# A change to a kernel

A Trainium2 kernel in raw Bass. Each change is traced through the code before it is run; then its result is given, and at the end why.

## The inputs

From the reference program:

~~~python
D_MODEL = 1024
BATCH = 1
SEQ = 512
DEPTH = 2
CHUNK = 64
MEM_LEN = 256
SGU_BLOCK = 128
A_GROUPS = 4
A_WIDTH = D_MODEL // 2
A_GROUP_DIM = A_WIDTH // A_GROUPS
POOL_WINDOWS = (2, 4, 8, 16)
B_WIDTH = D_MODEL // 2
B_GROUP_DIM = B_WIDTH // len(POOL_WINDOWS)
C_WIDTH = D_MODEL
CONV_K = 3
XATTN_HEADS = 4
XATTN_HEAD_DIM = D_MODEL // XATTN_HEADS
D_FF = ((8 * D_MODEL // 3 + 127) // 128) * 128
FFN_CONV_K = 3
LN_EPS = 1e-5
DEEPNORM_ALPHA = (2 * DEPTH) ** 0.25
DEEPNORM_BETA = (8 * DEPTH) ** -0.25
N_EVEN = (DEPTH + 1) // 2
N_ODD = DEPTH // 2
DEPTH_2 = 1
HEAD_DIM = 64
D_RWKV = 512
D_ATT = 512
D_MIX = D_RWKV + D_ATT
N_RWKV_HEADS = D_RWKV // HEAD_DIM
N_ATT_HEADS = D_ATT // HEAD_DIM
LORA_W = 64
LORA_A = 64
N_LEFT_CHUNKS = 8
BAND = (N_LEFT_CHUNKS + 1) * CHUNK
REL_CLIP = 128
N_REL = CHUNK + REL_CLIP
RMS_EPS = 1e-6
GN_EPS = 64e-5
D_SHIFT = 4 * D_RWKV + LORA_W + LORA_A
D_IN = D_SHIFT + 4 * D_ATT
_drawn_inputs = setup_inputs
def setup_inputs(seed=0):
    out = dict(first_inputs(seed))
    for name, value in second_inputs(seed + 1).items():
        if name != "x":
            out[name + "_2"] = value
    return out
def setup_inputs(seed=0):
    import zlib
    import numpy as np
    out = dict(_drawn_inputs(seed))
    spreads = {}
    factors = {'sgu_ln_g': 7.416,
     'sgu_ln_b': 8.0,
     'sgu_b': 2.964,
     'ffn_conv_b': 8.0,
     'b_ada_2': 4.616,
     'w2_2': 5.457,
     'k_k_2': 39.01,
     'k_a_2': 6.187,
     'lnx_g_2': 4.535,
     'lnx_b_2': 26.996,
     'q_norm_g_2': 8.0,
     'k_norm_g_2': 8.0,
     'rel_bias_2': 6.832}
    for name, (base, spread) in spreads.items():
        noise = np.random.default_rng([zlib.crc32(name.encode()), seed]).standard_normal(out[name].shape)
        drawn = base * np.exp(spread * noise) if base else spread * noise
        out[name] = jnp.asarray(drawn.astype(out[name].dtype))
    for name, factor in factors.items():
        out[name] = (out[name] * factor).astype(out[name].dtype)
    return out
~~~

## The kernel

This version passes the check below. Parts that the changes do not touch are left out, as marked.

~~~python
from contextlib import ExitStack
import concourse.bass as bass
from concourse import mybir
F = mybir.dt.float32
FR = mybir.dt.float32r
ALU = mybir.AluOpType
ACT = mybir.ActivationFunctionType
AX = mybir.AxisListType
P = 128
D = 1024
T = 512
DFF = 2816
ALPHA = 4.0 ** 0.25
NR = 4
NH = 5
# ... lines 16 to 27 left out
        self.sem, self.step, self.engine, self.latest = sem, step, engine, latest
        self.counted, self.values, self.n = counted, {}, 0
    def up(self, *names):
        self.n += self.step
        for name in names:
            self.values[name] = self.n
        self.latest[self.engine] = (self.sem, self.n)
        return self.sem, self.step
    def at(self, name):
        return self.sem, 1 if self.counted is None else self.counted[name]
# ... lines 38 to 40 left out
        self.idle, self.holder, self.place, self.former = list(range(8)), {}, {}, {}
# ... lines 42 to 45 left out
    def back(self, *names):
        self.idle += [self.place[name] for name in names]
    def tile(self, name):
        return self.tiles[self.place[name]]
# ... lines 50 to 54 left out
    def empties(self, name, sig, *events):
        got = sig.up(*events)
        self.values[name] = (sig.sem, sig.n)
        return got
def build(nc, I, out):
    with ExitStack() as ctx:
        def sb(name, shape, dt=F):
            return ctx.enter_context(nc.sbuf_tensor(name, shape, dt))
# ... lines 63 to 68 stand in the diff
        CST = sb("CST", [P, 144])
        VEC = sb("VEC", [P, 384])
        SM = sb("SM", [P, 256])
        with ExitStack() as operands:
            XH, XL = [operands.enter_context(nc.sbuf_tensor(name, [P, 8, T], FR)) for name in ("XH", "XL")]
            WH, WL = [[operands.enter_context(nc.sbuf_tensor(f"{name}{i}", [P, 2, 512], FR)) for i in range(NH)]
                      for name in ("WH", "WL")]
            MH, ML = [operands.enter_context(nc.sbuf_tensor(name, [P, 8, 256], FR)) for name in ("MH", "ML")]
        YH, YL = sb("YH", [P, 8, T]), sb("YL", [P, 8, T])
        VH, VL = [[sb(f"{name}{i}", [P, 2, 512]) for i in range(NH)] for name in ("VH", "VL")]
        LAST = sb("LAST", [P, 4096])
        PS = [ctx.enter_context(nc.psum_tensor(f"ps{i}", [P, 512], F)) for i in range(8)]
        d_x = nc.dram_tensor("spill_x", (P, 4096), F, kind="Internal").ap()
        d_g = nc.dram_tensor("spill_g", (P, 2048), F, kind="Internal").ap()
# ... lines 83 to 88 stand in the diff
                sems[name] = ctx.enter_context(nc.semaphore(name))
            return sems[name]
        blank, counted = Blank(), None
        for engines in (None, nc):
            latest, sigs = {}, {}
            def sig(name, engine, step=1):
                if name not in sigs:
# ... lines 96 to 103 stand in the diff
                counted = ({k: s.values for k, s in sigs.items()}, ps.values)
            else:
                block = ctx.enter_context(nc.Block())
                block.tensor(runs[0])
                block.vector(runs[1])
# ... lines 109 to 116 stand in the diff
    stats = SM[:, 64:112].rearrange("p (t j s) -> p t j s", t=4, j=2)
    mv = SM[:, 112:120].rearrange("p (t s) -> p t s", s=2)
    vr, rs = SM[:, 120:124], SM[:, 124:128]
    def big(off, n, a=None):
        v = BIG[:, off:off + n]
        return v if a is None else v.rearrange("p (a b) -> p a b", a=a)
    def late(off, n, a=None):
        v = LATE[:, off:off + n] if off < 4096 else LAST[:, off - 4096:off - 4096 + n]
        return v if a is None else v.rearrange("p (a b) -> p a b", a=a)
# ... lines 126 to 132 left out
    chunks, first = [], {}
    def w_cols(w, k0, pieces):
        v = w[k0:k0 + 256, :].rearrange("(k p) n -> p k n", p=P)
        at, got = 0, []
# ... lines 137 to 141 left out
        first[stage] = len(chunks)
# ... lines 143 to 145 left out
        first[stage] = len(chunks)
# ... lines 147 to 157 left out
    def pair(q):
        return min(2, 11 - 2 * q)
    def w_fast(l):
        first["ffn", l] = len(chunks)
        w = I["ffn_w_down"][l]
# ... lines 163 to 177 stand in the diff
            for b, c0 in enumerate((512, 1024, 0)):
# ... lines 179 to 231 left out
    gemm, turn = sig("gemm", "PE"), sig("turn", "PE")
    x_hi, x_lo = sig("x_hi", "A"), sig("x_lo", "V")
# ... lines 234 to 237 left out
    rel_in, rel_out, early_in = [sig(n, "dma", 16) for n in ("rel_in", "rel_out", "early_in")]
    ada_in = [sig(f"ada_in{i}", "dma", 16) for i in range(4)]
    kv_out = sig("kv_out", "A")
    start_v = sig("start_v", "V")
    ln_v, ln_g = sig("ln_v", "V"), sig("ln_g", "G")
    mix_pe, mix_a, mix_v, mix_g = sig("mix_pe", "PE"), sig("mix_a", "A"), sig("mix_v", "V"), sig("mix_g", "G")
    xa_pe, xa_a, xa_v = sig("xa_pe", "PE"), sig("xa_a", "A"), sig("xa_v", "V")
# ... lines 245 to 253 stand in the diff
            i = made["hi"]
            w = chunks[i][1]
            e.wait_ge(*w_in[raw_of[i]].at(i))
            if before(half_of, i) is not None:
                e.wait_ge(*gemm.at(("used", before(half_of, i))))
            if half_of[i] > 2 and i >= n_out2:
                e.wait_ge(*x_lo.at(("y2", 7)))
            e.activation(halves_of(i)[0][:, :, 0:w], raw(i)[:, :, 0:w], ACT.Copy).then_inc(*w_hi.up(i))
            made["hi"] += 1
    def lo_to(e, n):
        while made["lo"] < min(n, n_chunks):
# ... lines 265 to 268 left out
            e.tensor_tensor(wl[:, :, 0:w], raw(i)[:, :, 0:w], wh[:, :, 0:w].bitcast(F),
                            ALU.subtract).then_inc(*w_lo.up(i))
            made["lo"] += 1
    def load_to(e, n):
        while made["w"] < min(n, n_chunks):
            i = made["w"]
# ... lines 275 to 282 stand in the diff
                else:
                    to = raw(i)[:, at[0]:at[1], 0:w] if type(at) is tuple else raw(i)[:, :, at:at + w]
                e.dma_start(to, src).then_inc(*w_in[raw_of[i]].up(i))
            made["w"] += 1
    def mm3(e, o, lh, ll, rh, rl, start, stop):
        e.matmul(o, lh, rh, start=start, stop=False)
        e.matmul(o, lh, rl, start=False, stop=False)
        return e.matmul(o, ll, rh, start=False, stop=stop)
    def xa_x(kt, t):
        return XH[:, kt, 128 * t:128 * t + 128], XL[:, kt, 128 * t:128 * t + 128]
    def gemm_t(e, stage, nm, ntok=T, side=None, ready=None, order=(0, 1, 2, 3)):
        i0 = first[stage]
        bs = [ps.take((stage, m)) for m in range(nm)]
        for c in range(4):
            i = i0 + c
            wh, wl = halves_of(i)
            e.wait_ge(*w_lo.at(i))
            for m in range(nm):
                if c == 0:
                    for w in ps.vacant((stage, m)):
                        e.wait_ge(*w)
                for k in range(2):
                    kt = 2 * c + k
                    if ready and m == 0:
                        e.wait_ge(*ready(kt))
                    ms = slice(128 * m, 128 * m + 128)
                    r = mm3(e, bs[m][:, 0:ntok], wh[:, k, ms], wl[:, k, ms], XH[:, kt, 0:ntok], XL[:, kt, 0:ntok],
                            kt == 0, kt == 7)
                    if kt == 7:
                        r.then_inc(*gemm.up((stage, m), *[("used", i)] * (m == nm - 1)))
                    elif m == nm - 1 and k == 1:
                        r.then_inc(*gemm.up(("used", i)))
                if side and m == 1:
                    side()
            if side:
                side()
        ps.back(*[(stage, m) for m in order[:nm]])
    def gemm_c(e, stage, nm, side=None, per=2, each=iter(())):
# ... lines 321 to 368 left out
    def keys_act(e, l, *parts):
        for n in parts:
            hi_to(e, first["kvk", l, n] + 1)
            e.wait_ge(*gemm.at(("kvk", l, n)))
            e.activation(KT[:, n, :], ps.tile(("kvk", l, n))[:, 0:256], ACT.Copy).then_inc(
# ... lines 374 to 382 stand in the diff
                *ps.empties(("kvv", l, n, t), kv_out, ("v", l, n, t)))
    def gemm_late(e, stage, nm, turned, order=(0, 1, 2, 3), fill=None):
        i0 = first[stage]
# ... lines 386 to 415 left out
        i0 = first[stage]
        bs = [ps.take((stage, t)) for t in range(nt)]
        cut = nc4 - 4 if final else nc4
        def part(c, t):
            i = i0 + c
            wh, wl = halves_of(i)
            if t == 0:
                e.wait_ge(*w_lo.at(i))
            if c == 0:
                for w in ps.vacant((stage, t)):
                    e.wait_ge(*w)
            for k in range(2):
                kt = 2 * c + k
                if ready and t == 0:
                    e.wait_ge(*ready(kt))
                xh, xl = xs(kt, t)
                r = mm3(e, bs[t][:, :], xh, xl, wh[:, k, :], wl[:, k, :], kt == 0, kt == 2 * nc4 - 1)
            if c == nc4 - 1:
                r.then_inc(*gemm.up((stage, t), *[("used", i)] * (t == nt - 1)))
            elif t == nt - 1:
                r.then_inc(*gemm.up(("used", i)))
# ... lines 437 to 450 left out
    def turn_pe(e, n, t, src=None, halves=(0, 1)):
# ... lines 452 to 460 left out
    def turn_act(e, n, t, hi=XH, halves=(0, 1)):
# ... lines 462 to 465 left out
    def turn_dve(e, n, t, hi=XH, lo=XL, halves=(0, 1)):
# ... lines 467 to 472 left out
    KT, VT = late(0, 2048, 8), late(2048, 2048, 2)
# ... lines 474 to 543 left out
        e.tensor_copy(rp[:, 319:384], rp[:, 318:319].broadcast_to([8, 65])).then_inc(*start_v.up("rel"))
# ... lines 545 to 547 left out
        at = {
            "fcw0": I["ffn_conv_w"][0].rearrange("k (m c) -> (k m) c", c=P),
            "fcw1": I["ffn_conv_w"][1].rearrange("k (m c) -> (k m) c", c=P),
            "ccw": I["c_conv_w"][0].rearrange("k (m c) -> (k m) c", c=P),
            "fcb0": wide(I["ffn_conv_b"][0:1]), "fcb1": wide(I["ffn_conv_b"][1:2]),
            "rk": I["r_k_2"][0].rearrange("(a b) c -> a (b c)", b=2),
        }
        for name, src in (("psc", "pool_scale"), ("mu", "mu_shift_2"), ("w0", "w0_2"), ("a0", "a0_2"), ("kk", "k_k_2"),
                          ("ka", "k_a_2"), ("lxg", "lnx_g_2"), ("lxb", "lnx_b_2"), ("ng", "norm_g_2"), ("c", "c_2"),
                          ("ba", "b_ada_2")):
            at[name] = wide(I[src])
        got = []
# ... lines 560 to 577 left out
        for dst, src in vec_rows():
# ... lines 579 to 770 left out
    def ab_pool(e):
# ... lines 772 to 778 left out
        e.dma_start(lb, I["sgu_ln_b"][0].partition_broadcast(P)).then_inc(*mixw_in.up("mixw"))
# ... lines 780 to 785 stand in the diff
    def c_pe(e, turned):
# ... lines 787 to 812 left out
    def c_dve(e, turned):
# ... lines 814 to 842 left out
        for j in range(8):
            e.wait_ge(*x_hi.at(("c", j)))
# ... lines 845 to 851 stand in the diff
        if l == 0:
# ... lines 853 to 871 left out
        def turns(h):
            for mt in range(2):
                b = ps.take(("pt", l, h, mt))
                for w in ps.vacant(("pt", l, h, mt)):
                    e.wait_ge(*w)
                e.wait_ge(*xa_v.at(("p", l, h)))
                for t in range(4):
                    r = e.transpose(b[:, 128 * t:128 * t + 128], Pm[h % 3][:, t, 128 * mt:128 * mt + 128], ident)
                r.then_inc(*xa_pe.up(("pt", l, h, mt)))
                ps.back(("pt", l, h, mt))
        def values(h):
            for d in range(2):
                b = ps.take(("pv", l, h, d))
# ... lines 885 to 894 stand in the diff
        scores(1)
# ... lines 896 to 905 left out
    def cross_act(e, l, turned):
# ... lines 907 to 924 left out
        def scores(h):
            i = h % 3
            for tp in range(2):
# ... lines 928 to 931 left out
                for t in (2 * tp, 2 * tp + 1):
                    r = e.activation(Pm[i][:, t, :], v[:, t % 2, :], ACT.Exp, scale=0.0625, bias=mx[:, i, t:t + 1],
                                     accum_out=sm[:, i, t:t + 1])
                    if t % 2:
                        r.then_inc(*ps.empties(("s", l, h, tp), xa_a, ("e", l, h, tp)))
                    else:
                        r.then_inc(*xa_a.up())
        def turns(h):
            for mt in range(2):
# ... lines 941 to 959 stand in the diff
            if h < 3:
# ... lines 961 to 966 stand in the diff
        for b in range(2):
            lo_to(e, first["q", l, b] + 4 + NH)
        def scores(h):
# ... lines 970 to 982 left out
            for t in range(4):
                e.tensor_scalar(Pm[i][:, t, :], Pm[i][:, t, :], sm[:, i, t:t + 1], None,
                                ALU.mult).then_inc(*xa_v.up(("p", l, h)))
        def values(h):
            for d in range(2):
# ... lines 988 to 999 stand in the diff
    acc, one = SCR[:, 2056:2568], SM[:, 56:57]
# ... lines 1001 to 1053 left out
    hT = big(0, 11264, 22)
    gp = [SCR[:, 514 * i:514 * i + 514] for i in range(2)]
    gc = [SCR[:, 1028 + 512 * i:1540 + 512 * i] for i in range(2)]
    def up_pe(e, l, turned):
        side = side_slots(ada_step_pe(e)) if l else None
        if l == 0:
# ... lines 1060 to 1066 stand in the diff
            hi_to(e, first["kvk", 1, 1] + 1)
        turn_act(e, turned, 2)
        turn_act(e, turned, 3)
# ... lines 1070 to 1078 stand in the diff
                gelu_act(e, l, nb, i)
# ... lines 1080 to 1093 stand in the diff
        e.wait_ge(*ffn_v.at(("edge", l, i)))
        if nb:
            e.wait_ge(*ffn_v.at(("h", l, j - 2)))
        e.activation(gp[i][:, 2:514], ps.tile(key)[:, :], ACT.Copy).then_inc(*ps.empties(key, ffn_a, ("g", l, j)))
# ... lines 1098 to 1101 left out
    def up_dve(e, l, turned):
        side = side_slots(ada_step_dve(e))
        for i in range(2):
            e.wait_ge(*xa_a.at(("e", l, 3, 1)))
            e.memset(gp[i][:, 0:2], 0.0).then_inc(*ffn_v.up(("edge", l, i)))
        if l == 0:
            lo_to(e, first["kvk", 1, 1] + 1)
# ... lines 1109 to 1118 stand in the diff
                if l:
                    side()
            if nb < 10:
                lo_to(e, first["up", l, nb] + 4 + NH)
                for i in range(2):
# ... lines 1124 to 1135 stand in the diff
        j, c, g = 2 * nb + i, gc[i], gp[i]
        e.wait_ge(*ffn_a.at(("g", l, j)))
        e.tensor_scalar(c, g[:, 2:514], vec(f"fcw{l}", 44 + j), None, ALU.mult).then_inc(*ffn_v.up())
        e.wait_ge(*latest["V"])
# ... lines 1140 to 1144 left out
    def gated_dve(e, l, nb, i):
        j = 2 * nb + i
        e.wait_ge(*ffn_a.at(("gelu", l, j)))
        e.tensor_tensor(hT[:, j, :], gc[i], ps.tile((("up", l, nb), i))[:, :], ALU.mult).then_inc(
# ... lines 1149 to 1166 stand in the diff
        if name == "A":
            return hT[:, k, :]
        if name == "B":
            return ring[k % 2]
# ... lines 1171 to 1177 stand in the diff
        if name in "AB":
            return x
        if name in "CD":
            return x[:, 0:256 * pair(k)].rearrange("p (k n) -> p k n", n=256)
# ... lines 1182 to 1286 stand in the diff
            return mm3(e, ps.tile(key)[:, :], xh, xl, wh[:, k, :], wl[:, k, :], start, stop)
        for s, (name, k) in enumerate(ITEMS[0:22]):
            e.wait_ge(*w_lo.at(i0 + s))
# ... lines 1290 to 1342 left out
        for u in range(2):
            for q in range(2, 6):
                last(q, u)
# ... lines 1346 to 1368 stand in the diff
        for t in range(2):
# ... lines 1370 to 1380 left out
    def down_dve(e, l):
        n, i0 = ("ffn", l), first["ffn", l]
        limit = n_in2 if l else n_chunks
        def x(t, j):
            return XR[:, t, 512 * j:512 * j + 512]
        def stats_of(t, j):
            e.bn_stats(stats[:, t, j, :], x(t, j)).then_inc(*ln_v.up((n, t, j, "stats")))
        def scaled(t, j, src):
            return e.scalar_tensor_tensor(out=x(t, j), in0=x(t, j), scalar=ALPHA, in1=src, op0=ALU.mult, op1=ALU.add)
        def add(p, t, j):
            key = ("down", l, p, t % 2)
            e.tensor_tensor(x(t, j), x(t, j), ps.tile(key)[:, :], ALU.add).then_inc(*ps.empties(key, ln_v, (n, t, j)))
            e.wait_ge(*ln_v.at((n, t, j)))
        def row(t):
# ... lines 1395 to 1446 stand in the diff
            if l == 0 and t == 3:
# ... lines 1448 to 1467 left out
    s1, ss, rq = SM[:, 172:180], SM[:, 180:184], SM[:, 184:188]
# ... lines 1469 to 1491 left out
    B = [big(2048 * i, 2048) for i in range(6)]
    L = [late(2048 * i, 2048) for i in range(4)]
# ... lines 1494 to 1772 left out
    PER = {"r": 2, "v": 2}
# ... lines 1774 to 1788 left out
        runs = [run]
# ... lines 1790 to 1923 left out
    LW, TA, C = v4(B[0]), v4(B[1]), v4(B[2])
# ... lines 1925 to 2028 left out
        e.activation(B[2], B[2], ACT.Exp, scale=-1.0).then_inc(*pr_a.up("1/p"))
# ... lines 2030 to 2149 left out
    def b3(key, at=0, n=4):
# ... lines 2151 to 2167 left out
        turns, ka_at, nv_at = turns_of(t)
# ... lines 2169 to 2253 left out
        turns, ka_at, nv_at = turns_of(t)
# ... lines 2255 to 2277 left out
        turns, ka_at, nv_at = turns_of(t)
# ... lines 2279 to 2442 left out
                e.tensor_reduce(gm, y, AX.X, ALU.add).then_inc(*nm_v.up(("sum", t)))
# ... lines 2444 to 2548 left out
        runs = list(runs)
# ... lines 2550 to 2569 left out
        late = four_behind(att_pe_run(e))
# ... lines 2571 to 2583 left out
        late = four_behind(att_act_run(e))
# ... lines 2585 to 2602 left out
        late = four_behind(att_dve_run(e))
# ... lines 2604 to 2689 left out
    def gpsimd(e):
        e.memset(one, 1.0).then_inc(*ada_g.up("one"))
        start_pool(e)
        ab_pool(e)
# ... lines 2694 to 2701 stand in the diff
                for t in range(4):
# ... lines 2703 to 2705 left out
                k = l + (after == "mix")
# ... lines 2707 to 2712 stand in the diff
        start_sync(e)
# ... lines 2714 to 2717 left out
        for nb in range(1, 11):
# ... lines 2719 to 2771 left out
    arrays, I = {}, {}
# ... lines 2773 to 2777 left out
        I[name] = nc.dram_tensor(name, a.shape, _mybir.dt.from_np(a.dtype), kind="ExternalInput").ap()
# ... lines 2779 to 2782 left out
~~~

## The check

Each version is built for the chip and then run in the instruction-level simulator with its race detector on. The run must end, and the outputs must be finite and agree with the reference within bounds. A version can fail by a data race, a semaphore race, a deadlock, NaN or inf, wrong values, a read of memory that it has not written, or a refusal by the build. The simulator fills memory that was never written with NaN and refuses most reads of bytes that still belong to an earlier tile.

## Change 1, to the kernel above

~~~diff
--- before.py
+++ after.py
@@ -63,6 +63,9 @@
         XR = sb("XR", [P, 4, D])
         RAW = [sb(f"RAW{i}", [P, 2, 512]) for i in range(NR)]
         GB = sb("GB", [P, 2048])
+        with ExitStack() as rounded:
+            BIGR, LATER, SCRR = [rounded.enter_context(nc.sbuf_tensor(name, [P, n], FR))
+                                 for name, n in (("BIGR", 12288), ("LATER", 4096), ("SCRR", 3136))]
         BIG = sb("BIG", [P, 12288])
         LATE = sb("LATE", [P, 4096])
         SCR = sb("SCR", [P, 3136])
@@ -83,6 +86,7 @@
         d_b = nc.dram_tensor("spill_b", (P, 2048), F, kind="Internal").ap()
         d_rel = nc.dram_tensor("rel_padded", (8, 384), F, kind="Internal").ap()
         d_sum = [nc.dram_tensor(f"weight_sums{l}", (11, P, 4, 512), F, kind="Internal").ap() for l in range(2)]
+        d_tok = [nc.dram_tensor(f"token_sums{l}", (11, P, 768), F, kind="Internal").ap() for l in range(2)]
         sems = {}
         def semaphore(name):
             if name not in sems:
@@ -96,8 +100,8 @@
                     sigs[name] = Sig(semaphore(name), step, engine, latest, counted and counted[0][name])
                 return sigs[name]
             ps = Banks(PS, counted and counted[1])
-            runs = programs(nc, I, out, sig, ps, latest, XR, XH, XL, RAW, WH, WL, VH, VL, MH, ML, GB, BIG, LATE, LAST, SCR,
-                            CST, VEC, SM, d_x, d_g, d_b, d_rel, d_sum)
+            runs = programs(nc, I, out, sig, ps, latest, XR, XH, XL, RAW, WH, WL, VH, VL, MH, ML, GB, BIG, BIGR, LATE, LATER, LAST, SCR, SCRR,
+                            CST, VEC, SM, d_x, d_g, d_b, d_rel, d_sum, d_tok)
             if engines is None:
                 for run in runs:
                     run(blank)
@@ -109,8 +113,8 @@
                 block.scalar(runs[2])
                 block.gpsimd(runs[3])
                 block.sync(runs[4])
-def programs(nc, I, out, sig, ps, latest, XR, XH, XL, RAW, WH, WL, VH, VL, MH, ML, GB, BIG, LATE, LAST, SCR, CST,
-             VEC, SM, d_x, d_g, d_b, d_rel, d_sum):
+def programs(nc, I, out, sig, ps, latest, XR, XH, XL, RAW, WH, WL, VH, VL, MH, ML, GB, BIG, BIGR, LATE, LATER, LAST, SCR, SCRR, CST,
+             VEC, SM, d_x, d_g, d_b, d_rel, d_sum, d_tok):
     ident = CST[:, 0:128]
     invc = CST[:, 128:144]
     nhalf = SM[:, 0:32]
@@ -163,15 +167,15 @@
         for name, k in FAST:
             if name == "a":
                 chunks.append(([((0, 1), 512, w[128 * k:128 * k + 128, 0:512].unsqueeze(1)),
-                                ((1, 2), 512, d_sum[l][k][:, 1:2, :])], 512, (l, k)))
+                                ((1, 2), 512, d_sum[l][k][:, 2:3, :])], 512, ("t1", l, k)))
             if name == "b":
-                chunks.append(([((0, 1), 512, d_sum[l][k][:, 0:1, :]), ((1, 2), 512, d_sum[l][k][:, 3:4, :])], 512, (l, k)))
+                chunks.append(([((0, 2), 512, d_sum[l][k][:, 0:2, :])], 512, ("t3", l, k)))
             if name == "c":
                 chunks.append(([((0, 2), 512, w[1408 + 128 * k:1536 + 128 * k, :].rearrange("p (k n) -> p k n", k=2))],
                                512, None))
             if name == "e":
                 v = d_sum[l][2 * k:2 * k + pair(k)]
-                chunks.append(([((0, pair(k)), 512, v[:, :, 2, :].rearrange("k p n -> p k n"))], 512, (l, 2 * k + pair(k) - 1)))
+                chunks.append(([((0, pair(k)), 512, v[:, :, 3, :].rearrange("k p n -> p k n"))], 512, ("t4", l, 2 * k + pair(k) - 1)))
     w_keys(0, 0, 1, 2, 3, 4, 5, 6)
     for l in range(2):
         if l == 0:
@@ -245,9 +249,9 @@
     ffn_a, ffn_v = sig("ffn_a", "A"), sig("ffn_v", "V")
     ada_pe, ada_v, ada_g = sig("ada_pe", "PE"), sig("ada_v", "V"), sig("ada_g", "G")
     c_a = sig("c_act", "A")
-    sum_in, sum_out = [[sig(f"sum_{n}{h}", "dma", 16) for h in range(2)] for n in ("in", "out")]
-    sum_g, dn_g, dn_a = sig("sum_g", "G"), sig("dn_g", "G"), sig("dn_a", "A")
-    x_lo_g = sig("x_lo_g", "G")
+    sum_in = {name: [sig(f"sum_{name}{g}", "dma", 16) for g in range(2)] for name in ("t1", "t2", "t3", "t4")}
+    tok_out, tok_in = sig("tok_out", "dma", 16), [sig(f"tok_in{i}", "dma", 16) for i in range(2)]
+    dn_a = sig("dn_a", "A")
     made = {"hi": 0, "lo": 0, "w": 0}
     def hi_to(e, n):
         while made["hi"] < min(n, n_chunks):
@@ -275,8 +279,9 @@
             if before(raw_of, i) is not None:
                 e.wait_ge(*w_lo.at(before(raw_of, i)))
             if chunks[i][2] is not None:
-                for h in range(2):
-                    e.wait_ge(*sum_out[h].at(chunks[i][2]))
+                what, l, k = chunks[i][2]
+                for name in (("t2", "t3") if what == "t3" else (what,)):
+                    e.wait_ge(*sum_in[name][k // 6].at(l))
             for at, w, src in chunks[i][0]:
                 if at is None:
                     to = columns(raw(i), w)
@@ -374,9 +379,6 @@
                 *ps.empties(("kvk", l, n), kv_out, ("k", l, n)))
     def values_act(e, l, n):
         hi_to(e, first["kvv", l, n] + 2)
-        if (l, n) == (1, 0):
-            for h in range(2):
-                e.wait_ge(*sum_out[h].at((0, 10)))
         for t in range(2):
             e.wait_ge(*gemm.at(("kvv", l, n, t)))
             e.activation(VT[:, t, 256 * n:256 * n + 256], ps.tile(("kvv", l, n, t))[:, 0:256], ACT.Copy).then_inc(
@@ -780,6 +782,7 @@
         e.memset(xb[:, :, 0:16], 0.0).then_inc(*mix_g.up())
         e.memset(pp[0][:, 0:16], 0.0).then_inc(*mix_g.up())
         e.memset(pp[1][:, 0:16], 0.0).then_inc(*mix_g.up("edges"))
+        sums_pool(e, 0, 0)
         for t in range(4):
             norm_pool(e, "sgu", t)
     ch, cv = big(0, 4112, 8), big(4112, 4096, 8)
@@ -845,7 +848,9 @@
             e.tensor_tensor(XL[:, j, :], cv[:, j, :], XH[:, j, :].bitcast(F), ALU.subtract).then_inc(*x_lo.up(("c", j)))
     qT = big(0, 4096, 8)
     Pm = [big(4096 + 1024 * i, 1024, 4) for i in range(3)]
-    PT = [big(7168 + 1024 * i, 1024, 2) for i in range(2)]
+    PTh, PTl = [[v.rearrange("p (a b) -> p a b", a=2) for v in pair]
+                for pair in ((BIGR[:, 7168:8192], BIGR[:, 8192:9216]), (BIGR[:, 11264:12288], SCRR[:, 2048:3072]))]
+    Vh, Vl = [v.rearrange("p (a b) -> p a b", a=2) for v in (BIGR[:, 9216:11264], SCRR[:, 0:2048])]
     mx = SM[:, 32:44].rearrange("p (i t) -> p i t", i=3)
     sm = SM[:, 44:56].rearrange("p (i t) -> p i t", i=3)
     def cross_pe(e, l, turned):
@@ -885,10 +890,11 @@
                 for w in ps.vacant(("pv", l, h, d)):
                     e.wait_ge(*w)
                 for mt in range(2):
-                    e.wait_ge(*xa_a.at(("pt", l, h, mt)))
-                    e.wait_ge(*kv_out.at(("v", l, h, 1)))
-                    r = e.matmul(b[:, :], VT[:, mt, 256 * h + 128 * d:256 * h + 128 * d + 128], PT[h % 2][:, mt, :],
-                                 start=mt == 0, stop=mt == 1)
+                    e.wait_ge(*xa_v.at(("ptl", l, h, mt)))
+                    e.wait_ge(*xa_v.at(("vl", l, h)))
+                    c = slice(256 * h + 128 * d, 256 * h + 128 * d + 128)
+                    r = mm3(e, b[:, :], Vh[:, mt, c], Vl[:, mt, c],
+                            PTh[h % 2][:, mt, :], PTl[h % 2][:, mt, :], mt == 0, mt == 1)
                 r.then_inc(*xa_pe.up(("pv", l, h, d)))
                 ps.back(("pv", l, h, d))
         scores(0)
@@ -941,19 +947,27 @@
                 e.wait_ge(*xa_pe.at(("pt", l, h, mt)))
                 if h >= 2:
                     e.wait_ge(*xa_pe.at(("pv", l, h - 2, 1)))
-                e.activation(PT[h % 2][:, mt, :], ps.tile(("pt", l, h, mt))[:, :], ACT.Copy).then_inc(
-                    *ps.empties(("pt", l, h, mt), xa_a, ("pt", l, h, mt)))
+                e.activation(PTh[h % 2][:, mt, :], ps.tile(("pt", l, h, mt))[:, :], ACT.Copy).then_inc(
+                    *xa_a.up(("pt", l, h, mt)))
+        def memory(h):
+            c = slice(256 * h, 256 * h + 256)
+            e.wait_ge(*kv_out.at(("v", l, h, 1)))
+            e.activation(Vh[:, :, c], VT[:, :, c], ACT.Copy).then_inc(*xa_a.up(("vh", l, h)))
         def values(h):
             for d in range(2):
                 e.wait_ge(*xa_pe.at(("pv", l, h, d)))
                 e.activation(XH[:, 2 * h + d, :], ps.tile(("pv", l, h, d))[:, :], ACT.Copy).then_inc(
                     *x_hi.up(("xa", l, 2 * h + d)))
         scores(0)
+        memory(0)
         scores(1)
+        memory(1)
         scores(2)
         turns(0)
         values_act(e, l, 3)
         turns(1)
+        memory(2)
+        memory(3)
         values(0)
         scores(3)
         for h in range(1, 4):
@@ -961,6 +975,8 @@
                 turns(h + 1)
             values(h)
     def cross_dve(e, l, turned):
+        if l == 0:
+            e.wait_ge(*rel_out.at("rel"))
         lo_to(e, first["kvk", l, 6 if l else 7] + 1)
         turn_dve(e, turned, 2)
         turn_dve(e, turned, 3)
@@ -988,12 +1004,29 @@
                 e.wait_ge(*x_hi.at(("xa", l, 2 * h + d)))
                 e.tensor_tensor(XL[:, 2 * h + d, :], ps.tile(("pv", l, h, d))[:, :], XH[:, 2 * h + d, :].bitcast(F),
                                 ALU.subtract).then_inc(*ps.empties(("pv", l, h, d), x_lo, ("xa", l, 2 * h + d)))
+        def memory(h):
+            c = slice(256 * h, 256 * h + 256)
+            e.wait_ge(*xa_a.at(("vh", l, h)))
+            e.tensor_tensor(Vl[:, :, c], VT[:, :, c], Vh[:, :, c].bitcast(F), ALU.subtract).then_inc(*xa_v.up(("vl", l, h)))
+        def turns(h):
+            for mt in range(2):
+                e.wait_ge(*xa_a.at(("pt", l, h, mt)))
+                e.tensor_tensor(PTl[h % 2][:, mt, :], ps.tile(("pt", l, h, mt))[:, :], PTh[h % 2][:, mt, :].bitcast(F),
+                                ALU.subtract).then_inc(*ps.empties(("pt", l, h, mt), xa_v, ("ptl", l, h, mt)))
         scores(0)
+        memory(0)
         scores(1)
+        memory(1)
         scores(2)
+        turns(0)
+        turns(1)
         values(0)
+        memory(2)
+        memory(3)
         scores(3)
         for h in range(1, 4):
+            if h < 3:
+                turns(h + 1)
             values(h)
     mod = SM[:, 148:172]
     ada = [late(1024 * i, 1024, 2) for i in range(4)]
@@ -1060,7 +1093,7 @@
             keys_pe(e, 1, 0)
         gemm_late(e, ("up", l, 0), 4, turned, (2, 0, 3, 1), None if l else lambda: keys_pe(e, 1, 1))
         for nb in range(1, 11):
-            gemm_t(e, ("up", l, nb), 4, side=side, order=(2, 0, 3, 1))
+            gemm_t(e, ("up", l, nb), 4, side=side, order=(2, 0, 3, 1) if nb < 10 else (2, 3))
     def up_act(e, l, turned):
         if l == 0:
             keys_act(e, 1, 0)
@@ -1070,9 +1103,9 @@
         if l == 0:
             keys_act(e, 1, 1)
         for nb in range(10):
-            if (l, nb) == (1, 9):
-                item_hi(e, 1, 0)
-                item_hi(e, 1, 1)
+            if nb == 9:
+                item_hi(e, l, 0)
+                item_hi(e, l, 1)
             hi_to(e, first["up", l, nb] + 4 + NH)
             for i in range(2):
                 gate_act(e, l, nb, i)
@@ -1080,14 +1113,10 @@
         hi_to(e, first["up", l, 10] + 3 + NH)
         for i in range(2):
             gate_act(e, l, 10, i)
-            item_hi(e, l, i if l == 0 else 2 + i)
+            item_hi(e, l, 2 + i)
         hi_to(e, first["up", l, 10] + 4 + NH)
         gelu_act(e, l, 10, 0)
-        if l == 0:
-            item_hi(e, 0, 2)
         gelu_act(e, l, 10, 1)
-        if l == 0:
-            item_hi(e, 0, 3)
     def gate_act(e, l, nb, i):
         j, key = 2 * nb + i, (("up", l, nb), 2 + i)
         e.wait_ge(*gemm.at(key))
@@ -1109,10 +1138,14 @@
         turn_dve(e, turned, 2)
         turn_dve(e, turned, 3)
         for nb in range(11):
-            if (l, nb) == (1, 9):
-                item_lo(e, 1, 0)
-                item_lo(e, 1, 1)
+            if nb == 9:
+                item_lo(e, l, 0)
+                item_lo(e, l, 1)
+            if nb > 6:
+                token_sums(e, l, 2 * nb - 13)
             for c in range(4 if nb else 0):
+                if nb > 5 and c == 2:
+                    token_sums(e, l, 2 * nb - 12)
                 if l:
                     side()
                 lo_to(e, first["up", l, nb] + min(c + 1, 3 if nb == 10 else 4) + NH)
@@ -1124,12 +1157,10 @@
                     conv_dve(e, l, nb, i)
                     gated_dve(e, l, nb, i)
         conv_dve(e, l, 10, 0)
-        if l == 0:
-            item_lo(e, 0, 0)
+        item_lo(e, l, 2)
         conv_dve(e, l, 10, 1)
+        item_lo(e, l, 3)
         gated_dve(e, l, 10, 0)
-        if l == 0:
-            item_lo(e, 0, 1)
         gated_dve(e, l, 10, 1)
         lo_to(e, first["up", l, 10] + 4 + NH)
     def conv_dve(e, l, nb, i):
@@ -1149,18 +1180,68 @@
             *ps.empties((("up", l, nb), i), ffn_v, ("h", l, j)))
     ITEMS = [(name.upper(), k) for name, k in FAST if name in "ab"]
     ITEMS += [(name, q) for q in range(6) for name in "CD"] + [("E", q) for q in range(6)]
-    on_pool = ("B", "D")
     ring = [big(11264 + 512 * i, 512) for i in range(2)]
+    LOADED = [("B", k) for k in range(11)] + [("D", q) for q in range(6)]
     U = [SCR[:, 1028 + 512 * u:1540 + 512 * u] for u in range(2)]
+    Y = [SCR[:, 512 * u:512 * u + 512] for u in range(2)]
+    def token_place(l):
+        return (late(1536, 512), late(2816, 256)) if l == 0 else (late(5120, 512), late(5632, 256))
+    def token_sums(e, l, k):
+        pair_of, last = token_place(l)
+        s3, s2 = pair_of[:, 0:256], pair_of[:, 256:512]
+        a11, a21, a12, a22 = hT[:, k, 0:256], hT[:, k, 256:512], hT[:, 11 + k, 0:256], hT[:, 11 + k, 256:512]
+        if k:
+            e.wait_ge(*tok_out.at((l, k - 1)))
+        elif l == 0:
+            e.wait_ge(*xa_pe.at(("pv", 0, 3, 1)))
+        else:
+            e.wait_ge(*gemm.at(("kvv", 1, 3, 1)))
+        e.wait_ge(*ffn_v.at(("h", l, 11 + k)))
+        e.tensor_tensor(s3, a11, a21, ALU.subtract).then_inc(*ffn_v.up())
+        e.wait_ge(*latest["V"])
+        e.tensor_tensor(a21, a21, a22, ALU.subtract).then_inc(*ffn_v.up(("s1", l, k)))
+        e.wait_ge(*latest["V"])
+        e.tensor_tensor(s2, a21, a11, ALU.subtract).then_inc(*ffn_v.up())
+        e.wait_ge(*latest["V"])
+        e.tensor_tensor(last, a12, s2, ALU.add).then_inc(*ffn_v.up(("s", l, k)))
+    def token_out(e, l, k):
+        pair_of, last = token_place(l)
+        e.wait_ge(*ffn_v.at(("s", l, k)))
+        e.dma_start(d_tok[l][k][:, 0:512], pair_of).then_inc(*tok_out.up())
+        e.dma_start(d_tok[l][k][:, 512:768], last).then_inc(*tok_out.up((l, k)))
+    def token_in(e, l, i):
+        name, k = LOADED[i]
+        if i >= 2:
+            e.wait_ge(*x_lo.at(("item", l, ITEMS.index(LOADED[i - 2]))))
+        elif l == 0:
+            e.wait_ge(*rel_out.at("rel"))
+            e.wait_ge(*xa_pe.at(("pv", 0, 3, 1)))
+        else:
+            e.wait_ge(*xa_pe.at(("pv", 1, 3, 1)))
+        if name == "B":
+            e.wait_ge(*tok_out.at((l, k)))
+            e.dma_start(ring[i % 2], d_tok[l][k][:, 0:512]).then_inc(*tok_in[i % 2].up((l, i)))
+        else:
+            e.wait_ge(*tok_out.at((l, 10)))
+            e.dma_start(ring[i % 2][:, 0:256 * pair(k)].rearrange("p (k n) -> p k n", n=256),
+                        d_tok[l][2 * k:2 * k + pair(k), :, 512:768].rearrange("k p n -> p k n")).then_inc(
+                *tok_in[i % 2].up((l, i)))
     def item_last(n):
         name, q = ITEMS[n]
         if name in "AB":
             return n
         return 22 + min(2 * q + 1, 10) if name in "CD" else 33 + q
+    RINGED = [n for kind in ("AB", "D", "E") for n in range(2, 40) if ITEMS[n][0] in kind]
     def item_home(l, n):
-        if l and n < 4:
-            return [x[:, 2 * n:2 * n + 2, :].rearrange("p a n -> p (a n)") for x in (MH, ML)]
-        s = (n - 4 * l) % 8
+        name, q = ITEMS[n]
+        if n < 2:
+            if l:
+                return [x[:, 2 * n:2 * n + 2, :].rearrange("p a n -> p (a n)") for x in (MH, ML)]
+            return [LATER[:, at:at + 512] for at in ((512, 1024), (2304, 3328))[n]]
+        if name == "C":
+            w = 256 * pair(q)
+            return [BIGR[:, 1024 * q + i * w:1024 * q + i * w + w] for i in range(2)]
+        s = RINGED.index(n) % 8
         return XH[:, s, :], XL[:, s, :]
     def item_from(n):
         name, k = ITEMS[n]
@@ -1171,7 +1252,7 @@
         if name == "C":
             return hT[:, 11 + 2 * k:11 + 2 * k + pair(k), 0:256]
         if name == "D":
-            return hT[:, 2 * k:2 * k + pair(k), 0:256]
+            return ring[(11 + k) % 2][:, 0:256 * pair(k)].rearrange("p (k n) -> p k n", n=256)
         return hT[:, 11 + 2 * k:11 + 2 * k + pair(k), 256:512].rearrange("p k (u n) -> p k u n", u=2)
     def item_view(n, x):
         name, k = ITEMS[n]
@@ -1182,105 +1263,80 @@
         return x.rearrange("p (u k n) -> p k u n", u=2, k=2)[:, 0:pair(k), :, :]
     def item_hi(e, l, n):
         name, k = ITEMS[n]
-        if l and n < 4:
-            for h in range(2):
-                e.wait_ge(*sum_out[h].at((1, 10)))
-        elif n < 8 + 4 * l:
+        if n < 2:
+            e.wait_ge(*(gemm.at(("kvv", 1, 3, 1)) if l else xa_pe.at(("pv", 0, 3, 1))))
+        elif name == "C":
+            for a in range(2 * k, 2 * k + pair(k)):
+                e.wait_ge(*x_lo.at(("item", l, ITEMS.index(("A", a)))))
+        elif RINGED.index(n) < 8:
             e.wait_ge(*gemm.at((("up", l, 10), 3)))
         else:
-            e.wait_ge(*gemm.at(("used", first["ffn", l] + item_last(n - 8))))
-        if name in "AB":
-            e.wait_ge(*dn_g.at(("s", l, k)))
-        elif name == "D":
-            e.wait_ge(*dn_g.at(("s4", l, 2 * k + pair(k) - 1)))
+            e.wait_ge(*gemm.at(("used", first["ffn", l] + item_last(RINGED[RINGED.index(n) - 8]))))
+        if name == "A":
+            e.wait_ge(*ffn_v.at(("s1", l, k)))
+        elif name in "BD":
+            i = LOADED.index((name, k))
+            e.wait_ge(*tok_in[i % 2].at((l, i)))
         else:
             e.wait_ge(*ffn_v.at(("h", l, 10 + 2 * k + pair(k))))
         e.activation(item_view(n, item_home(l, n)[0]), item_from(n), ACT.Copy).then_inc(*x_hi.up(("item", l, n)))
     def item_lo(e, l, n):
-        if ITEMS[n][0] in on_pool:
-            return
         e.wait_ge(*x_hi.at(("item", l, n)))
         hi, lo = item_home(l, n)
         e.tensor_tensor(item_view(n, lo), item_from(n), item_view(n, hi).bitcast(F), ALU.subtract).then_inc(
             *x_lo.up(("item", l, n)))
-    def item_lo_pool(e, l, n):
-        e.wait_ge(*x_hi.at(("item", l, n)))
-        hi, lo = item_home(l, n)
-        e.tensor_tensor(item_view(n, lo), item_from(n), item_view(n, hi).bitcast(F), ALU.subtract).then_inc(
-            *x_lo_g.up(("item", l, n)))
-    def sum_tile(l, h):
-        return LATE[:, 512 + 1024 * h:1536 + 1024 * h] if l == 0 else LAST[:, 1024 * h:1024 * h + 1024]
-    def sum_load(e, l, j):
-        k, h = j // 2, j % 2
-        if k:
-            e.wait_ge(*sum_out[h].at((l, k - 1)))
-        else:
-            e.wait_ge(*(gemm.at(("kvv", 1, 3, 1)) if l else xa_pe.at(("pv", 0, 3, 1))))
-        w = I["ffn_w_down"][l].rearrange("(i r) (j n) -> r i j n", i=2, j=2)
-        to = sum_tile(l, h).rearrange("p (i j n) -> p i j n", i=2, j=2)
-        for i in range(2):
-            e.dma_start(to[:, i, :, :], w[128 * k:128 * k + 128, i, :, 256 * h:256 * h + 256]).then_inc(*sum_in[h].up((l, k)))
-    def sums_pool(e, l):
-        sum_load(e, l, 0)
-        sum_load(e, l, 1)
-        for j in range(22):
-            k, h = j // 2, j % 2
-            x = sum_tile(l, h)
-            b11, b12, b21, b22 = [x[:, 256 * i:256 * i + 256] for i in range(4)]
-            e.wait_ge(*sum_in[h].at((l, k)))
-            e.tensor_tensor(b22, b22, b12, ALU.subtract).then_inc(*sum_g.up(("t3", l, j)))
-            e.tensor_tensor(b12, b12, b11, ALU.subtract).then_inc(*sum_g.up(("t1", l, j)))
-            e.wait_ge(*sum_g.at(("t3", l, j)))
-            e.tensor_tensor(b11, b11, b22, ALU.add).then_inc(*sum_g.up(("t2", l, j)))
-            e.wait_ge(*sum_g.at(("t2", l, j)))
-            e.tensor_tensor(b21, b21, b11, ALU.subtract).then_inc(*sum_g.up(("t4", l, j)))
-            e.wait_ge(*sum_g.at(("t4", l, j)))
-            e.dma_start(d_sum[l][k][:, :, 256 * h:256 * h + 256], x.rearrange("p (i n) -> p i n", i=4)).then_inc(
-                *sum_out[h].up((l, k)))
-            if 1 <= j < 21:
-                sum_load(e, l, j + 1)
+    def sums_pool(e, l, step):
+        w = I["ffn_w_down"][l]
+        place = {"t2": 0, "t3": 1, "t1": 2, "t4": 3}
+        def part(name, g):
+            return d_sum[l][6 * g:6 + 5 * g, :, place[name], :].rearrange("k p n -> p k n")
+        def block(r, c, g):
+            return w[1408 * r + 768 * g:1408 * r + 768 + 640 * g, 512 * c:512 * c + 512].rearrange("(k p) n -> p k n", p=P)
+        def copied(name, g, src):
+            e.dma_start(part(name, g), src).then_inc(*sum_in[name][g].up((l, "copy")))
+        def added(name, g, src):
+            e.wait_ge(*sum_in[name][g].at((l, "copy")))
+            e.dma_start(part(name, g), src, accum_op=ALU.add).then_inc(*sum_in[name][g].up(l))
+        for g in range(2):
+            if step == 0:
+                copied("t1", g, block(0, 1, g))
+                copied("t3", g, block(0, 1, g))
+            if step == 1:
+                added("t1", g, block(0, 0, g))
+                added("t3", g, block(1, 1, g))
+            if step == 2:
+                e.wait_ge(*sum_in["t3"][g].at(l))
+                copied("t2", g, part("t3", g))
+            if step == 3:
+                added("t2", g, block(0, 0, g))
+            if step == 4:
+                e.wait_ge(*sum_in["t2"][g].at(l))
+                copied("t4", g, part("t2", g))
+            if step == 5:
+                added("t4", g, block(1, 0, g))
+    def tokens_pool(e, l):
+        for k in range(9):
+            token_out(e, l, k)
+            if k > 1 and k < 4:
+                token_in(e, l, k - 2)
     def down_pool(e, l):
-        if l == 0:
-            e.wait_ge(*rel_out.at("rel"))
-        def rest(k):
-            n = ITEMS.index(("B", k))
-            item_lo_pool(e, l, n)
-            e.wait_ge(*(x_lo.at(("item", l, ITEMS.index(("A", k))))))
-            e.tensor_tensor(hT[:, k, 0:256], hT[:, 11 + k, 0:256], ring[k % 2][:, 256:512], ALU.subtract).then_inc(
-                *dn_g.up(("s4", l, k)))
-        for k in range(11):
-            a11, a21, a22 = hT[:, k, 0:256], hT[:, k, 256:512], hT[:, 11 + k, 256:512]
-            s3, s2 = ring[k % 2][:, 0:256], ring[k % 2][:, 256:512]
-            e.wait_ge(*ffn_v.at(("h", l, 11 + k)))
-            if k >= 2:
-                e.wait_ge(*dn_g.at(("s4", l, k - 2)))
-            e.tensor_tensor(s3, a11, a21, ALU.subtract).then_inc(*dn_g.up(("s3", l, k)))
-            e.wait_ge(*dn_g.at(("s3", l, k)))
-            e.tensor_tensor(a21, a21, a22, ALU.add).then_inc(*dn_g.up(("s1", l, k)))
-            e.wait_ge(*dn_g.at(("s1", l, k)))
-            e.tensor_tensor(s2, a21, a11, ALU.subtract).then_inc(*dn_g.up(("s", l, k)))
-            if k:
-                rest(k - 1)
-        rest(10)
-        for q in range(3):
-            item_lo_pool(e, l, 23 + 2 * q)
-        for u in range(2):
-            e.wait_ge(*ln_v.at((("ffn", l), "sum", u)))
-            for name, t, j in (("x12", u, 1), ("x21", 2 + u, 0), ("x22", 2 + u, 1)):
-                x = XR[:, t, 512 * j:512 * j + 512]
-                e.wait_ge(*ln_v.at((("ffn", l), "p7" if name == "x22" else name, u)))
-                e.tensor_tensor(x, x, U[u], ALU.add).then_inc(*dn_g.up((name, l, u)))
-        for q in range(3, 6):
-            item_lo_pool(e, l, 23 + 2 * q)
+        token_out(e, l, 9)
+        for i in range(2, 9):
+            token_in(e, l, i)
+            if i == 2:
+                token_out(e, l, 10)
+        for i in range(9, 17):
+            token_in(e, l, i)
     def down_pe(e, l):
         n, i0 = ("ffn", l), first["ffn", l]
         if l == 0:
             values_pe(e, 1, 0)
+        ps.back((("up", l, 10), 0), (("up", l, 10), 1))
         def operand(m, at):
             hi, lo = item_home(l, m)
             return hi[:, at:at + 128], lo[:, at:at + 128]
         def ready(m):
-            e.wait_ge(*(x_lo_g if ITEMS[m][0] in on_pool else x_lo).at(("item", l, m)))
+            e.wait_ge(*x_lo.at(("item", l, m)))
         def product(key, m, at, i, k, start, stop):
             wh, wl = halves_of(i)
             xh, xl = operand(m, at)
@@ -1346,23 +1402,29 @@
                 if (u, q) in ((0, 5), (1, 3)):
                     behind(u)
         ps.back(*[("down", l, 4, u) for u in range(2)])
+    def items_at(s):
+        got = [s + 8] if s < 14 else []
+        got += [ITEMS.index(("C", q)) for q, at in enumerate((2, 6, 10, 13, 16, 18)) if at == s]
+        got += [ITEMS.index(("D", q)) for q in range(6) if 14 + q == s]
+        return got + [ITEMS.index(("E", q)) for q, at in enumerate((20, 21, 23, 25, 27, 29)) if at == s]
     def down_act(e, l):
         n, i0 = ("ffn", l), first["ffn", l]
         limit = n_in2 if l else n_chunks
         item_hi(e, l, 4)
         if l == 0:
             values_act(e, 1, 0)
-        item_hi(e, l, 5)
-        item_hi(e, l, 6)
-        for s in range(35):
+        for m in (5, 6, 7):
+            item_hi(e, l, m)
+        for s in range(33):
             if s == 20:
                 for u in range(2):
                     e.wait_ge(*gemm.at(("down", l, 1, u)))
                     e.activation(U[u], ps.tile(("down", l, 1, u))[:, :], ACT.Copy).then_inc(
                         *ps.empties(("down", l, 1, u), dn_a, ("u", l, u)))
             hi_to(e, min(i0 + s + 1 + NH, limit))
-            if s + 7 < 40:
-                item_hi(e, l, s + 7)
+            for m in items_at(s):
+                item_hi(e, l, m)
+        hi_to(e, min(i0 + 35 + NH, limit))
         if l == 0:
             rows_ln_act(e, n, i0 + 35)
             return
@@ -1395,52 +1457,62 @@
             u = t % 2
             if t < 2:
                 e.wait_ge(*gemm.at(("down", l, 2, u)))
+                e.wait_ge(*ln_v.at((n, "x11", u)))
                 add(2, t, 0)
                 stats_of(t, 0)
                 e.wait_ge(*gemm.at(("down", l, 3, u)))
-                e.wait_ge(*dn_g.at(("x12", l, u)))
+                e.wait_ge(*ln_v.at((n, "x12", u)))
                 add(3, t, 1)
                 stats_of(t, 1)
             else:
                 e.wait_ge(*gemm.at(("down", l, 4, u)))
-                e.wait_ge(*dn_g.at(("x21", l, u)))
+                e.wait_ge(*ln_v.at((n, "x21", u)))
                 add(4, t, 0)
                 stats_of(t, 0)
             norm_g_dve(e, XR[:, t, :], n, t, 2, GB[:, 0:1024], gb_in.at(n))
         def row_end(t):
             norm_b_dve(e, XR[:, t, :], n, t, GB[:, 1024:2048])
-        for m in (4, 5, 6):
+        for m in (4, 5, 6, 7):
             item_lo(e, l, m)
         for s in range(33):
-            if s == 20:
-                for u in range(2):
+            for u in range(2):
+                if s == 20:
                     e.wait_ge(*dn_a.at(("u", l, u)))
                     scaled(u, 0, U[u]).then_inc(*ln_v.up((n, "x11", u)))
-                for u in range(2):
-                    p5 = ps.tile(("down", l, 5, u))[:, :]
-                    e.wait_ge(*gemm.at(("down", l, 5, u)))
-                    scaled(u, 1, p5).then_inc(*ln_v.up((n, "x12", u)))
-                    scaled(2 + u, 1, p5).then_inc(*ps.empties(("down", l, 5, u), ln_v, (n, "x22", u)))
-            if s == 21:
-                for u in range(2):
+                if s == 21:
                     e.wait_ge(*gemm.at(("down", l, 6, u)))
                     e.wait_ge(*ln_v.at((n, "x11", u)))
                     e.tensor_tensor(U[u], U[u], ps.tile(("down", l, 6, u))[:, :], ALU.add).then_inc(
                         *ps.empties(("down", l, 6, u), ln_v, (n, "sum", u)))
-                for u in range(2):
-                    p7 = ps.tile(("down", l, 7, u))[:, :]
+                    e.wait_ge(*ln_v.at((n, "sum", u)))
+                    e.wait_ge(*gemm.at(("down", l, 5, u)))
+                    e.tensor_tensor(Y[u], ps.tile(("down", l, 5, u))[:, :], U[u], ALU.subtract).then_inc(
+                        *ps.empties(("down", l, 5, u), ln_v, (n, "y", u)))
+                if s == 22:
                     e.wait_ge(*gemm.at(("down", l, 7, u)))
-                    scaled(2 + u, 0, p7).then_inc(*ln_v.up((n, "x21", u)))
+                    scaled(2 + u, 0, ps.tile(("down", l, 7, u))[:, :]).then_inc(*ln_v.up((n, "ax21", u)))
+                if s == 23:
+                    e.wait_ge(*ln_v.at((n, "y", u)))
+                    scaled(u, 1, Y[u]).then_inc(*ln_v.up((n, "x12", u)))
+                if s == 24:
+                    scaled(2 + u, 1, Y[u]).then_inc(*ln_v.up((n, "ax22", u)))
+                if s == 25:
+                    e.wait_ge(*ln_v.at((n, "ax22", u)))
+                    e.tensor_tensor(x(2 + u, 1), x(2 + u, 1), ps.tile(("down", l, 7, u))[:, :], ALU.subtract).then_inc(
+                        *ps.empties(("down", l, 7, u), ln_v, (n, "x22", u)))
+                if s == 26:
+                    e.wait_ge(*ln_v.at((n, "ax21", u)))
+                    e.tensor_tensor(x(2 + u, 0), x(2 + u, 0), U[u], ALU.add).then_inc(*ln_v.up((n, "x21", u)))
+                if s == 28:
                     e.wait_ge(*ln_v.at((n, "x22", u)))
-                    e.tensor_tensor(x(2 + u, 1), x(2 + u, 1), p7, ALU.add).then_inc(
-                        *ps.empties(("down", l, 7, u), ln_v, (n, "p7", u)))
-            if s == 28:
-                for u in range(2):
-                    e.wait_ge(*dn_g.at(("x22", l, u)))
                     stats_of(2 + u, 1)
             lo_to(e, min(i0 + s + 1 + NH, limit))
-            if s + 7 < 40:
-                item_lo(e, l, s + 7)
+            if s == 1:
+                token_sums(e, l, 9)
+            if s == 5:
+                token_sums(e, l, 10)
+            for m in items_at(s):
+                item_lo(e, l, m)
         for t in range(4):
             if l == 0 and t == 2:
                 turn_dve(e, n, 0)
@@ -2694,8 +2766,13 @@
         for l in range(2):
             for name, after, g, b in (("mix", "xa", "ln_xa_g", "ln_xa_b"), ("xa", "ffn", "ln_ffn_g", "ln_ffn_b"),
                                       ("ffn", "mix", "ln_mix_g", "ln_mix_b")):
+                if name == "mix":
+                    sums_pool(e, l, 1)
+                if name == "xa":
+                    sums_pool(e, l, 3)
                 if name == "ffn":
-                    sums_pool(e, l)
+                    sums_pool(e, l, 5)
+                    tokens_pool(e, l)
                     down_pool(e, l)
                 if (name, l) == ("ffn", 1):
                     early_pool(e)
@@ -2707,6 +2784,12 @@
                 if k < 2:
                     e.wait_ge(*ln_v.at(((name, l), 3)))
                     load_gb(e, (after, k), I[g][k], I[b][k])
+                if name == "mix":
+                    sums_pool(e, l, 2)
+                if name == "xa":
+                    sums_pool(e, l, 4)
+                if (name, l) == ("ffn", 0):
+                    sums_pool(e, 1, 0)
         second_pool(e)
     def sync(e):
         ahead = NH + NR
~~~

### Trace

1. Hunks in order.
 - Allocation: BIGR, LATER, SCRR (float32r) taken and released ahead of BIG, LATE, SCR; new DRAM `d_tok`; argument lists.
 - `w_fast`: plane order in `d_sum`, tags `("t1", l, k)` and so on. Signals: `sum_in` per sum and group, `tok_out`, `tok_in`; `sum_out`, `sum_g`, `dn_g`, `x_lo_g` go. `load_to` waits accordingly; `values_act` loses a wait.
 - Cross attention: P and V split into high and low parts, new DVE `memory`/`turns`, a `rel_out` wait.
 - Up: block 10 returns only banks 2 and 3; items 0 to 3 and token sums move earlier.
 - Down: token sums on DVE, DRAM trip into `ring`, new `item_home`, weight sums by accumulating DMA, combination on DVE only, new schedule `items_at`.
 - Pool main loop: steps 0 to 5 of `sums_pool`.

2. Aliases. BIGR 12288, LATER 4096, SCRR 3136 are followed by BIG, LATE, SCR with the same widths in the same order, as XH…ML are by YH…LAST. Offsets therefore coincide and no space is added. PTh takes 7168:9216, Vh 9216:11264, PTl[0] 11264:12288, PTl[1] SCR 2048:3072, Vl SCR 0:2048. All lie inside (SCR ends at 3136) and are disjoint from qT and Pm (0:7168).

3. Do the changed signs still give the product? New: s1=a21−a22, s2=s1−a11, s3=a11−a21, s4=a12+s2; t1=b11+b12, t3=b12+b22, t2=t3+b11, t4=t2+b21.
 - U = a11·b11 + s2·t2 = (a21−a22)(b11+b12+b22) − a11(b12+b22).
 - Y = s1·t1 − U = −(a21−a22)b22 + a11(b12+b22). Y + s4·b22 = a11·b12 + a12·b22: right.
 - s3·t3 + U + a22·t4 = a21·b11 + a22·b21: right.
 - Y − s3·t3 = a21·b12 + a22·b22: right.
 The code subtracts p5−U and x−p7, and adds U to x21. `token_sums` computes s3 before overwriting a21. Planes t2=0, t3=1, t1=2, t4=3 match the loads.

4. Accumulating DMAs. Pool issues them, as the Trainium skill's DMA page requires for accumulation, and it warns that an accumulate needs the earlier DMA's semaphore. `added` waits `(l, "copy")`, value 16 at l=0, before adding to 32. Step 2 waits t3 at 32 before copying it; step 4 waits t2. Groups are chunks 0:6 and 6:11, rows 0:768 and 768:1408; `k // 6` agrees, and the E pairs (4,5),(6,7) do not straddle.
 Can the l=1 copy into t1 bring the l=0 value 32 early? `sums_pool(e, 1, 0)` follows Pool's wait on `ln_v` ((ffn,0),3), which depends on all the l=0 chunk loads, each behind its `sum_in` wait. Closed.

5. Cross attention order. ACT turns(h) waits pv of h−2; DVE turns(h) waits that ACT signal, so PTl is not overwritten under PE. Both engines read one PSUM bank, DVE only after ACT's `("pt", …)`, and vacancy now comes from DVE's `ptl`. PE pv(0) needs ptl(0) and vl(0): both come before DVE turns(1). `memory(2)` and `memory(3)` on ACT follow `values_act(e, l, 3)`. DVE values(0) needs ACT values(0), which precedes ACT scores(3). No cycle in the printed lines; PE's order after scores(1) is left out.

6. Does Vl in SCR collide with gp's edges? DVE's own `values(3)` waits x_hi from ACT, which waits pv(l,3,1), and the `memset` of `gp` comes later on DVE. Closed. PTl[0] lies in the former ring, whose old first write waited on `rel_out`; `cross_dve` now waits that at l=0. Vh lies under hT, which was written without such a wait.

7. LATE at l=0: items 0 and 1 use 512:1536, 2304:2816, 3328:3840; token sums 1536:2048 and 2816:3072. Layer 1's keys 0 and 1 use 0:512, and V head 0 uses 2048:2304 and 3072:3328. Disjoint, so the removed wait in `values_act` has nothing left to guard. At l=1, items use MH/ML columns 0:1024 and token sums LAST 1024:1792: disjoint, after gemm kvv(1,3,1).

8. Token sums: nb=6 c=2 gives k=0 (needs h 11, available); nb=7 gives 1, 2; nb=10 gives 7, 8; down s=1 gives 9, s=5 gives 10 (h 21). Each waits tok_out(k−1), so only one k's pair of DMAs is in flight on `tok_out`, and the awaited value is the full count. `tok_in[i % 2]` has one in flight, because token_in(i) waits x_lo of i−2.

9. Deadlock over Pool order? token_in(2) follows token_out(9), which needs DVE s=1; token_in(3) follows token_out(10), DVE s=5. So B2 and A9 must have n≥9, and B3 and A10 n≥13. Available before 13 are A0–A9 and B0–B2: thirteen items, exactly n=0..12. A suitable order exists, with B trailing A by some seven; FAST is left out, so this stays open, although the exact fit is consistent with the constants.

10. XH ring: RINGED index r waits r−8. From s=2 on, item s+8 waits item s, chunk s. D0 at s=14 waits n=14; E at 20, 21, 23, 25, 27, 29 wait chunks 20, 21, 23, 25, 27, 29. At step s the weights reach s+NH, so PE can reach each. C_q overwrites hT rows 2q and 2q+1 after x_lo of both A items; DVE's reads in `token_sums` end earlier, with a wait after s2.

11. Banks: products 1, 5, 6, 7 hold eight. p1 is emptied at s=20, p6 and p5 at s=21, p7 only at s=25. Chunk 22 needs four banks for products 2 and 3. Would a p7 bank among them block PE while DVE's `lo_to` at s=22 waits chunk 22? Six banks are free by s=21; the `ps.back` order is left out, and only a p7-early order would hang.

12. DVE combination: U += p6 waits x11; Y waits sum; x22 waits ax22; row waits x11, x12, x21. Stats at s=28 wait x22. Y lies in SCR 0:1024, over gp, whose last use is block 10. Closed.

13. Pool no longer waits for late down results, so `early_pool` starts sooner at l=1; its own waits are left out.

14. Forecast. No certain fault appears. The riskiest new access is the C item's write over hT, closed by `e.wait_ge(*x_lo.at(("item", l, ITEMS.index(("A", a)))))`. The residual risks are the hidden FAST order, the bank order and `early_pool`: first a hang, then a race. A pass is the likelier result.

Verdict before the run: it passes the check (chance of passing: 73 in 100).

### Result

The version deadlocked.

~~~text
DeadlockException: Deadlock detected!
simulate(): machine quiescent with 13 timeline(s) still parked — deadlock:
  Core 0: DVE waits for ACT, ACT waits for PL, PL waits for DVE.
  Core 0: DVE is stuck at I-12140 (TensorTensor, kernel.py:1286): x_hi (Sem108) is 50 and must be >= 51. ACT I-15380 (Activation, kernel.py:1282) would add 1, but ACT is stuck at it; 129 more instructions would add to it.
  Core 0: ACT is stuck at I-15380 (Activation, kernel.py:1282): tok_in0 (Sem153) is 16 and must be >= 32. PL I-17375 (DMACopy, kernel.py:1223) would add 16, but comes 3 instructions after I-17371, where PL is stuck; 16 more instructions would add to it.
  Core 0: PL is stuck at I-17371 (DMACopy, kernel.py:1210): ffn_v (Sem139) is 
~~~

## Trying a fix

ACT waits in `item_hi` for `tok_in0` 32, the load `token_in(0, 2)` of B2. Pool stands before that load, at the first DMA of `token_out`; three instructions ahead fits k=9. Its `ffn_v` numbers are cut. That signal comes from `token_sums(e, l, 9)` at DVE's s=1, but DVE is at `item_lo`, `x_hi` 50 of 51. So B2 is item 8 or earlier, likely 6, and step 9's assumed n≥9 is wrong. The Pool order of `down_pool` set this off. The same slip recurs: `token_out(e, l, 10)` needs s=5 while B3, and likely B4 and B5, are wanted before it. Loads of early B items must precede both stores; reordering Pool alone leaves DVE's schedule intact.

~~~diff
--- before.py
+++ after.py
@@ -1321,8 +1321,9 @@
                 token_in(e, l, k - 2)
     def down_pool(e, l):
-        token_out(e, l, 9)
         for i in range(2, 9):
             token_in(e, l, i)
-            if i == 2:
+            if i == 4:
+                token_out(e, l, 9)
+            if i == 6:
                 token_out(e, l, 10)
         for i in range(9, 17):
~~~

Loads 2 to 4 wait only for B0 to B2, items up to 8, so Pool reaches store 9 without needing s=1. Store 9 then frees sum 10 at s=5; loads 5 and 6 need B3 and B4, and store 10 gates only B10 and the D items. Both layers share the order. The remaining risks are the hidden FAST order, the bank order around product 7 and a race that the hang concealed. Chance of passing: 70 in 100.

The patched version passed the check.

The run confirms that issuing loads 2 to 4 ahead of store 9, and loads 5 and 6 ahead of store 10, removes the cycle; the patched version was not run on a chip. The cure gives up issuing both stores sooner. "Likely 6", and B4 and B5 "likely", guess at left-out lines; trips 4 and 6 were not tested singly. "Loads 2 to 4 wait only for B0 to B2" is false: `e.wait_ge(*tok_out.at((l, k)))` also waits, for stores already issued. "Loads of early B items must precede both stores" is too strict for B5 and B6, whose loads the passing patch puts between the two stores. "Store 10 gates only B10 and the D items" holds for the `tok_out` waits alone: on Pool's queue loads 7 to 9 stand behind store 10 too, so B7 must be item 13 or later, which rests on the left-out FAST.

## Why change 1 failed

The rule comes from the code and the message: an in-order queue must not hold a needed load behind a wait that is met only after that load's consumer has run.

Before the change, Pool computed the token sums in SBUF itself. The B items had no load to wait for, and each `rest(k - 1)` needed no sum later than k. A chip would hang too: the Trainium skill's DMA page puts semaphore waits on the issuing sequencer before dispatch.

The trace in hindsight. Step 9 found the right place and bounds: B2 needs n≥9 and B3 n≥13. It then accepted "a suitable order exists" because "the exact fit is consistent with the constants", and left the order open because FAST is not printed.

The removed Pool loop fixes enough of FAST. There `rest(k - 1)` ran before the next trip, so `s(4)` came after `rest(2)`, whose `item_lo_pool` waited `x_hi` of B2. A4 and B4 waited `dn_g.at(("s", l, k))`, and ACT took items in order. B2 therefore precedes every A and B item numbered 4 or more; at most A0 to A3, B0, B1 and B3 stand before it, so n≤7. The same argument puts B3 before every A and B item numbered 5 or more; at most A0 to A4, B0, B1, B2 and B4 stand before it, so n≤9. Both contradict step 9's bounds, and the "trailing A by some seven" order could not have passed before. Step 14's "No certain fault appears" is false for the same reason.

Step 11's p7 hang did not occur in the patched version, which leaves the bank order as the change made it.

To carry over. When a change moves a consumer's loads behind stores on one in-order queue, find which loop trip produces each store and compare it with the first item that needs each load; the waits of the passing kernel can bound an order whose table is not printed.
